# A change to a kernel

A Trainium2 kernel in Tile. Each change is traced through the code before it is run; then its result is given, and at the end why.

## The inputs

From the reference program:

~~~python
D_MODEL = 1024
BATCH = 1
SEQ = 512
DEPTH = 2
CHUNK = 64
HEAD_DIM = 64
SWA_HEADS = 8
SWA_KV_HEADS = 2
SWA_GROUP = SWA_HEADS // SWA_KV_HEADS
SWA_WINDOW = 128
SWA_WIN_CHUNKS = (SWA_WINDOW + CHUNK - 1) // CHUNK
RWKV_HEADS = 4
RWKV_W_RANK = 64
RWKV_A_RANK = 64
RWKV_G_RANK = 128
RWKV_GN_EPS = 64e-5
FOX_HEADS = 4
FOX_BLOCK = 128
DSA_HEADS = 4
IDX_HEADS = 4
IDX_DIM = 64
DSA_TOPK_MAX = 256
DSA_BLOCK = 128
D_FF = 2816
N_EXPERTS = 8
TOP_K = 2
D_FF_EXPERT = 1408
N_DENSE = (DEPTH + 1) // 2
N_MOE = DEPTH // 2
N_BRANCHES = 4
DN_ALPHA = (2 * DEPTH) ** 0.25
DN_BETA = (8 * DEPTH) ** -0.25
LN_EPS = 1e-5
ATTN_SCALE = HEAD_DIM ** -0.5
IDX_SCALE = IDX_DIM ** -0.5
IDX_W_SCALE = IDX_HEADS ** -0.5
SWA_Q = SWA_HEADS * HEAD_DIM
SWA_KV = SWA_KV_HEADS * HEAD_DIM
RWKV_W = RWKV_HEADS * HEAD_DIM
FOX_W = FOX_HEADS * HEAD_DIM
DSA_W = DSA_HEADS * HEAD_DIM
MIX_WIDTHS = (SWA_Q, RWKV_W, FOX_W, DSA_W)
MIX_WIDTH = SWA_Q + RWKV_W + FOX_W + DSA_W
D_IN = sum(IN_GROUPS)
~~~

The reference program's inputs, by name, type and shape:

~~~text
x: float32 [1, 512, 1024]
w_in: float32 [2, 1024, 7368]
swa_sinks: float32 [2, 8]
rwkv_mu: float32 [2, 1024]
rwkv_w0: float32 [2, 256]
rwkv_w_up: float32 [2, 64, 256]
rwkv_a0: float32 [2, 256]
rwkv_a_up: float32 [2, 64, 256]
rwkv_g_up: float32 [2, 128, 256]
rwkv_k_k: float32 [2, 256]
rwkv_k_a: float32 [2, 256]
rwkv_r_k: float32 [2, 4, 64]
rwkv_gn_g: float32 [2, 256]
rwkv_gn_b: float32 [2, 256]
fox_f_bias: float32 [2, 4]
gate_bias: float32 [2, 4, 1024]
w_branch: float32 [2, 1280, 1024]
w_out: float32 [2, 1024, 1024]
ln_g: float32 [2, 2, 1024]
ln_b: float32 [2, 2, 1024]
ffn_w1: float32 [1, 1024, 2816]
ffn_w3: float32 [1, 1024, 2816]
ffn_w2: float32 [1, 2816, 1024]
router_w: float32 [1, 1024, 8]
router_b: float32 [1, 8]
exp_w1: float32 [1, 8, 1024, 1408]
exp_w3: float32 [1, 8, 1024, 1408]
exp_w2: float32 [1, 8, 1408, 1024]
~~~

## The kernel

This version passes the check below. Parts that the changes do not touch are left out, as marked.

~~~python
import math
from contextlib import ExitStack
import numpy as np
import concourse.bass as bass
import concourse.tile as tile
from concourse import mybir
F32 = mybir.dt.float32
F32R = mybir.dt.float32r
BF16 = mybir.dt.bfloat16
I32 = mybir.dt.int32
AF = mybir.ActivationFunctionType
OP = mybir.AluOpType
AX = mybir.AxisListType
PSUM = bass.MemoryType.PSUM
P = 128
T = 512
D = 1024
KB = D // P
TB = T // P
FF = 2816
FB = FF // P
NE = 8
FE = 1408
EB = FE // P
C = 64
NCH = T // C
# ... lines 27 to 31 left out
TAGS = dict(rw=26, qk=10, o=12, pt=7, v=4, x=8, lc=4)
WBUFS = (2, 3)
MBUFS = dict(wraw=4, whi=3, wlo=3)
NS = 160
# ... lines 36 to 38 left out
PTAGS = dict(mm=3, s=1, t=1, o=1, r=1, y=1)
VC_SWA, VC_FOX, VC_F, VC_DSA, VC_WI = 0, 128, 384, 388, 452
NVC = 456
class Net:
# ... lines 43 to 49 stand in the diff
        self.pp = ctx.enter_context(tc.tile_pool(name="pp", bufs=2, space=PSUM))
        with tc.tile_pool(name="tmpc", bufs=1) as tp:
            self.consts(tp)
        self.scope = ctx.enter_context(ExitStack())
        self.vec = self.scope.enter_context(tc.tile_pool(name="vec", bufs=1))
        self.sp = self.scope.enter_context(tc.tile_pool(name="sp", bufs=2))
        self.rf = self.scope.enter_context(tc.tile_pool(name="rf", bufs=1))
# ... lines 57 to 61 left out
    def bt(self, tag, dt=F32):
        return self.rf.tile([P, T], dt, name="bt_" + tag, tag=tag, bufs=TAGS[tag])
    def raw(self):
        return self.wp.tile([P, 1024], F32, name="wraw", tag="wraw", bufs=WBUFS[0])
    def split(self, src, n, tag="w"):
# ... lines 67 to 69 left out
        shp = src.shape
# ... lines 71 to 74 left out
        with self.tc.high_priority():
            nc.scalar.copy(h, src)
            nc.vector.tensor_sub(l, src, h.bitcast(F32))
        return h, l
    def load_w(self, src, k, n):
        raw = self.raw()[:, :k * n].rearrange("p (k c) -> p k c", k=k)
        with self.tc.high_priority():
            self.nc.sync.dma_start(raw, src.rearrange("(k p) c -> p k c", p=P))
        return self.split(raw, k * n)
    def mm3(self, ps, wh, wl, xh, xl, start, stop):
        mm = self.nc.tensor.matmul
        mm(ps, wh, xh, start=start, stop=False)
        mm(ps, wh, xl, start=False, stop=False)
        mm(ps, wl, xh, start=False, stop=stop)
    def consts(self, tp):
# ... lines 90 to 92 left out
        nc.gpsimd.affine_select(self.ident, self.ident, pattern=[[1, P]], base=0, channel_multiplier=-1,
# ... lines 94 to 102 left out
        nc.gpsimd.affine_select(self.m_causal, self.m_causal, pattern=[[-1, P]], base=0, channel_multiplier=1,
# ... lines 104 to 106 left out
        nc.gpsimd.affine_select(self.tri, self.tri, pattern=[[1, P]], base=0, channel_multiplier=-1,
# ... lines 108 to 114 left out
        for half in range(2):
            s = selt[32 * half:32 * half + 32]
            nc.gpsimd.affine_select(s, s, pattern=[[1, 4]], base=0, channel_multiplier=-1,
# ... lines 118 to 125 left out
        for par in range(2):
            for r in range(2):
                s = self.m_rw[64 * r:64 * r + 64, par, :]
                ac = 0 if par == 0 else 1
                for cb in range(2):
                    strict = cb == ac
                    sub = s[:, 64 * cb:64 * cb + 64]
                    nc.gpsimd.affine_select(sub, sub, pattern=[[1, 64]], base=-1 if strict else 0,
                                            channel_multiplier=-1, compare_op=OP.is_ge, fill=0.0)
# ... lines 135 to 146 left out
        nc.gpsimd.iota(ii, pattern=[[0, 1]], base=0, channel_multiplier=1)
        nc.gpsimd.iota(jj, pattern=[[1, 64]], base=0, channel_multiplier=0)
# ... lines 149 to 161 left out
        for l in range(6):
            nc.vector.tensor_scalar(t, jqf[:, 0, l], -1.0, 1.0, op0=OP.mult, op1=OP.add)
# ... lines 164 to 167 left out
        nc.vector.tensor_scalar(t, iqf[:, 0, 0:1].to_broadcast([P, 64]), -1.0, 1.0, op0=OP.mult, op1=OP.add)
# ... lines 169 to 175 left out
    def load_x(self, src):
        self.x = []
        for tb in range(TB):
            xt = [self.bt(self.xtag), self.bt(self.xtag)]
            for h in range(2):
                self.nc.sync.dma_start(xt[h], src[tb * P:(tb + 1) * P, h * 512:(h + 1) * 512])
# ... lines 182 to 185 left out
    def new_xt(self):
        self.xh = self.xp.tile([P, KB, T], F32R, name="xh", tag="xh")
        self.xl = self.xp.tile([P, KB, T], F32R, name="xl", tag="xl")
    def transpose_x(self, tb, tags=("mm", "s")):
        nc = self.nc
        ts = slice(tb * P, (tb + 1) * P)
        for hf in range(2):
# ... lines 193 to 196 left out
            h = self.xh[:, hf * 4:hf * 4 + 4, ts]
            nc.scalar.copy(h, p3)
            nc.vector.tensor_sub(self.xl[:, hf * 4:hf * 4 + 4, ts], p3, h.bitcast(F32))
    def ln_consts(self, layer, which):
        nc = self.nc
        out = []
        for n in ("ln_g", "ln_b"):
            t = [self.bt(self.ctag), self.bt(self.ctag)]
            for h in range(2):
                nc.sync.dma_start(t[h], self.I[n][layer, which:which + 1, h * 512:(h + 1) * 512].to_broadcast([P, 512]))
            out.append(t)
        return out
    def stats(self, tb, half):
        if half == 0:
            self.st[tb] = self.sp.tile([P, 2, 6], F32, name="bst", tag="bst", bufs=4)
        self.nc.vector.bn_stats(self.st[tb][:, half], self.x[tb][half])
    def layer_norm(self, tb, g, b, spread=False):
# ... lines 214 to 218 left out
        nc.vector.tensor_scalar(rs, mv[:, 1:2], 1e-5, None, op0=OP.add)
        nc.gpsimd.tensor_tensor(rs, rs, self.mhalf[:, 0:1], op=OP.pow)
        if spread:
            nm = self.sp.tile([P, 1], F32, name="nm", tag="nm", bufs=2)
            nc.vector.scalar_tensor_tensor(nm, mv[:, 0:1], -1.0, rs, op0=OP.mult, op1=OP.mult)
# ... lines 224 to 230 stand in the diff
        for h in range(2):
            nc.vector.scalar_tensor_tensor(x[h], x[h], rs, b[h], op0=OP.mult, op1=OP.add)
    def load_vecs(self, layer):
        nc, I = self.nc, self.I
        rows = self.bt("pt")[0:64, 0:P]
        self.vo = {}
        r = 0
        nc.vector.memset(rows, 0.0)
        for name, src in (("mu", I["rwkv_mu"][layer]), ("w0", I["rwkv_w0"][layer]), ("a0", I["rwkv_a0"][layer]),
# ... lines 240 to 242 left out
            n = src.shape[0] // P
            nc.sync.dma_start(rows[r:r + n, :], src.rearrange("(n p) -> n p", p=P))
# ... lines 245 to 247 left out
        nc.tensor.transpose(pt[:, 0:64], rows, self.ident[0:64, 0:64])
# ... lines 249 to 253 left out
        nc.vector.tensor_scalar(self.V1[:, m:m + 8], self.V[:, m:m + 8], -1.0, 1.0, op0=OP.mult, op1=OP.add)
# ... lines 255 to 267 left out
    def vcol(self, name, g, half=False):
        t = self.V1 if half else self.V
# ... lines 270 to 279 left out
    def proj_b(self, layer, *pieces):
        h, l = self.load_cols(layer, pieces)
        ps = self.ps("mm")
        for k in range(KB):
            self.mm3(ps, h[:, k], l[:, k], self.xh[:, k], self.xl[:, k], k == 0, k == KB - 1)
# ... lines 285 to 320 left out
    def v_proj(self, layer):
        nc, I = self.nc, self.I
        accs = [self.ps(t) for t in ("s", "t", "o", "mm")]
        w = I["w_in"][layer]
        for q in range(4):
# ... lines 326 to 332 left out
            for kk in range(2):
                k = q * 2 + kk
                for tb in range(TB):
                    ts = slice(tb * P, (tb + 1) * P)
                    a = accs[tb][:, :NVC]
                    xh, xl = self.xh[:, k, ts], self.xl[:, k, ts]
# ... lines 339 to 342 left out
        for tb in range(TB):
# ... lines 344 to 431 left out
        for tb in range(TB):
# ... lines 433 to 442 left out
        for tb in range(TB):
# ... lines 444 to 517 left out
    def rwkv_prep(self, g, r, k, wa, th, bonus):
# ... lines 519 to 527 left out
        for tb in range(TB):
# ... lines 529 to 536 left out
        for tb in range(TB):
# ... lines 538 to 541 left out
        ps = self.ps("r")
        nc.tensor.matmul(ps, self.wa_up[0:64, gs], th[0:64], start=True, stop=True)
        lw = self.bt("rw")
        nc.scalar.activation(lw, ps, AF.Tanh, scale=0.5, bias=self.vcol("w0", g, True))
        nc.vector.tensor_scalar(lw, lw, -0.5 * c, -0.5 * c, op0=OP.mult, op1=OP.add)
        ps = self.ps("r")
        nc.tensor.matmul(ps, self.wa_up[64:128, gs], wa[64:128], start=True, stop=True)
        a = self.bt("rw")
        nc.scalar.activation(a, ps, AF.Tanh, scale=0.5, bias=self.vcol("a0", g, True))
        nc.vector.tensor_scalar(a, a, 0.5, 0.5, op0=OP.mult, op1=OP.add)
        L, e_cur = self.bt("rw"), self.bt("rw")
        for tb in range(TB):
# ... lines 554 to 567 left out
        for q in range(2):
            for par in range(2):
                rows = slice(64 * par, 64 * par + 64)
# ... lines 571 to 576 left out
        for tb in range(TB):
# ... lines 578 to 581 left out
    def rwkv(self, layer, pr):
# ... lines 583 to 603 left out
        for tb in range(TB):
# ... lines 605 to 610 left out
            for half in range(2):
                src = slice(64 * half, 64 * half + 64)
# ... lines 613 to 623 left out
        for c0 in (0, 4):
# ... lines 625 to 627 left out
            for c1 in (c0, c0 + 2):
                am = []
                for par in range(2):
                    rows = slice(64 * par, 64 * par + 64)
# ... lines 632 to 655 left out
            def each(fn):
                ps = self.ps("r")
                for i in range(8):
                    for par in range(2):
                        rows = slice(64 * par, 64 * par + 64)
# ... lines 661 to 670 left out
            for j in range(2):
                for par in range(2):
                    rows = slice(64 * par, 64 * par + 64)
# ... lines 674 to 686 left out
            for ch in range(c0, c0 + 4):
                ps = self.ps("r")
                for g in range(2):
                    for par in range(2):
                        rows = slice(64 * par, 64 * par + 64)
# ... lines 692 to 698 left out
                for g in range(2):
                    i = (ch - c0) * 2 + g
                    for par in range(2):
                        rows = slice(64 * par, 64 * par + 64)
# ... lines 703 to 711 left out
            for tb in (c0 // 2, c0 // 2 + 1):
                yps = self.ps("y")
                for half in range(2):
# ... lines 715 to 719 left out
                    for g in range(2):
                        for par in range(2):
                            rows = slice(64 * par, 64 * par + 64)
# ... lines 723 to 727 left out
                    for g in range(2):
                        for par in range(2):
                            rows = slice(64 * par, 64 * par + 64)
# ... lines 731 to 737 left out
                    if ch < NCH - 1:
# ... lines 739 to 741 left out
                        for g in range(2):
                            for par in range(2):
                                rows = slice(64 * par, 64 * par + 64)
# ... lines 745 to 751 left out
                        for par in range(2):
                            rows = slice(64 * par, 64 * par + 64)
# ... lines 754 to 786 left out
        ps = self.proj_b(layer, (GATE0 + i * D + c * P, P))
# ... lines 788 to 791 left out
    def merge(self, layer):
        tc, nc, I = self.tc, self.nc, self.I
# ... lines 794 to 802 left out
        for n, (name, i, nkb, r0) in enumerate(order):
            wb = I["w_branch"][layer, r0:r0 + nkb * P, :]
            oh = [self.o[(name, k)][0] for k in range(nkb)]
# ... lines 806 to 831 left out
            self.sp = self.rf = self.ctx.enter_context(tc.tile_pool(name="mp", bufs=1))
        self.proj_a(lambda k0, nk, c0: I["w_out"][layer, k0 * P:(k0 + nk) * P, c0:c0 + 512], KB,
                    lambda k, ts: (mh[k][:, ts], ml[k][:, ts]), layer, 0)
    def proj_a(self, wsrc, nk, lhs, layer, which):
# ... lines 836 to 844 left out
        def take(tb, half, acc):
            xs = self.x[tb][half]
            nc.vector.scalar_tensor_tensor(xs, xs, ALPHA, acc, op0=OP.mult, op1=OP.add)
            self.stats(tb, half)
        for half in range(2):
            accs = [self.ps(t) for t in ("s", "t", "o", "mm")]
            late = []
            for k0 in range(0, nk, 2):
                m = min(2, nk - k0)
                h, l = self.load_w(wsrc(k0, m, half * 512), m, 512)
                if half and k0 >= nk - 2 * WBUFS[1]:
# ... lines 856 to 860 left out
            for tb in range(TB):
                for k, h, l in late:
                    mm(accs[tb], k, tb, h, l)
                with self.hot():
                    take(tb, half, accs[tb])
                if half:
# ... lines 867 to 873 left out
        self.xsrc = self.xs[layer * 2 + which]
# ... lines 875 to 881 left out
    def after(self, layer, which, tb):
        self.store_x(tb, self.xs[layer * 2 + which])
# ... lines 884 to 890 left out
    def hidden(self, w1, w3, nf):
        nc = self.nc
        gh, gl = [], []
        for f in range(nf):
                pss = []
                for w in (w1, w3):
                    h, l = self.load_w(w[:, f * P:(f + 1) * P], KB, P)
                    ps = self.ps("mm")
                    for k in range(KB):
                        self.mm3(ps, h[:, k], l[:, k], self.xh[:, k], self.xl[:, k], k == 0, k == KB - 1)
# ... lines 901 to 905 left out
                nc.scalar.copy(a, s)
# ... lines 907 to 911 left out
        I = self.I
        gh, gl = self.hidden(I["ffn_w1"][0], I["ffn_w3"][0], FB)
        self.proj_a(lambda k0, nk, c0: I["ffn_w2"][0, k0 * P:(k0 + nk) * P, c0:c0 + 512], FB,
                    lambda k, ts: (gh[k][:, ts], gl[k][:, ts]), 0, 1)
    def moe_raw(self):
        i = self.nraw = getattr(self, "nraw", -1) + 1
# ... lines 918 to 923 stand in the diff
    def moe_split(self, src, hi=None, lo=None):
        nc = self.nc
        if hi is None:
            i = self.nsp = getattr(self, "nsp", -1) + 1
            hi = self.alt("whi", i, WBUFS[1], F32R)
            lo = self.alt("wlo", i, WBUFS[1], F32R)
        n = src.shape[-1]
        with self.tc.high_priority():
            nc.scalar.copy(hi[:, :n], src)
            nc.vector.tensor_sub(lo[:, :n], src, hi[:, :n].bitcast(F32))
        return hi, lo
    def route_begin(self):
        nc, I, mp = self.nc, self.I, self.rf
# ... lines 937 to 940 left out
        it = lambda name, shape, pat, base, cm: (mp.tile([P] + shape, F32, name=name), pat, base, cm)
        self.num = {}
        for name, n, pat, base, cm in (("e", NE, [[1, NE]], 0, 0), ("s", NS, [[1, NS]], 0, 0),
                                       ("t", TB, [[P, TB]], 0, 1)):
            t = mp.tile([P, n], F32, name="num_" + name)
            nc.gpsimd.iota(t, pattern=pat, base=base, channel_multiplier=cm, allow_small_or_imprecise_dtypes=True)
            self.num[name] = t
        new = lambda name, shape: mp.tile([P] + shape, F32, name=name)
        self.tris = mp.tile([P, P], BF16, name="tris")
        nc.vector.memset(self.tris, 1.0)
        nc.gpsimd.affine_select(self.tris, self.tris, pattern=[[1, P]], base=-1, channel_multiplier=-1,
# ... lines 952 to 954 left out
        self.sb = mp.tile([P, NS], BF16, name="num_sb")
        nc.vector.tensor_scalar(self.sb, self.num["s"], 1.0, None, op0=OP.add)
        self.pb = mp.tile([P, TB, 3], BF16, name="num_pb")
        nc.vector.memset(self.pb[:, :, 2], 1.0)
        nc.gpsimd.iota(self.pb[:, :, 0], pattern=[[0, TB]], base=0, channel_multiplier=1,
                       allow_small_or_imprecise_dtypes=True)
        nc.gpsimd.iota(self.pb[:, :, 1], pattern=[[1, TB]], base=0, channel_multiplier=0,
                       allow_small_or_imprecise_dtypes=True)
        self.top = new("top", [TB, 8])
        self.idx = mp.tile([P, TB, 8], mybir.dt.uint32, name="idx")
        self.idf = new("idf", [TB, 2])
        self.oh = new("oh", [2, TB, NE])
        self.M = mp.tile([P, TB, NE], BF16, name="M")
        self.cum = new("cum", [TB, NE])
        self.rank = new("rank", [TB, NE])
    def route_tb(self, tb):
        nc, mp = self.nc, self.rf
        xT = mp.tile([P, KB, P], F32, name="xT", tag="xg", bufs=2)
        for hf in range(2):
# ... lines 974 to 977 left out
            (nc.vector.tensor_copy if hf else nc.scalar.copy)(xT[:, hf * 4:hf * 4 + 4], p3)
        ps = self.ps("r")
# ... lines 980 to 986 left out
        for j in range(2):
            nc.vector.tensor_scalar(self.oh[:, j, tb], self.num["e"], self.idf[:, tb, j:j + 1], None, op0=OP.is_equal)
        nc.vector.tensor_add(self.M[:, tb], self.oh[:, 0, tb], self.oh[:, 1, tb])
        ps = self.ps("y")
# ... lines 991 to 993 left out
        nc.vector.scalar_tensor_tensor(self.rank[:, tb], ps[:, 0:NE], 1.0, self.M[:, tb], op0=OP.add, op1=OP.mult)
    def dispatch(self):
        nc, mp = self.nc, self.rf
        ps = self.ps("o")
        self.tok = mp.tile([P, 10], I32, name="tok")
# ... lines 999 to 1001 left out
        def number(a, b):
            nc.vector.tensor_scalar(tf[:, a:b], p2[:, a:b, 1], float(P), None, op0=OP.mult)
            nc.vector.tensor_add(self.tok[:, a:b], tf[:, a:b], p2[:, a:b, 0])
        for e in range(NE):
            oh = mp.tile([P, TB, NS], BF16, name="ohs", tag="ohs", bufs=3)
            for tb in range(TB):
                nc.vector.tensor_scalar(oh[:, tb], self.sb, self.rank[:, tb, e:e + 1], None, op0=OP.is_equal)
            for tb in range(TB):
                nc.tensor.matmul(p2[:, e], oh[:, tb, 0:P], self.pb[:, tb], start=tb == 0, stop=tb == TB - 1,
                                 skip_group_check=True)
            r = 32 * (e % 4)
            for tb in range(TB):
                nc.tensor.matmul(p2[r:r + 32, 8 + e // 4], oh[:, tb, P:NS], self.pb[:, tb], start=tb == 0,
# ... lines 1015 to 1020 left out
                number(8, 9)
                self.more_tokens(0)
            if e == 7:
                number(4, 8)
# ... lines 1025 to 1032 stand in the diff
    def tokens(self, e):
        nc = self.nc
        g = self.gather(self.xsrc, self.tok[:, e:e + 1], "xg")
        self.turn_rows(g, e % 2)
    def turn_rows(self, g, i):
        nc = self.nc
        for hf in range(2):
            pt = self.ps("ry"[hf])
            for j in range(4):
                nc.tensor.transpose(pt[:, j * P:(j + 1) * P], g[:, (hf * 4 + j) * P:(hf * 4 + j + 1) * P], self.ident)
            p3 = pt.rearrange("p (a b) -> p a b", a=4)
            h = self.xe[:, i, 0, hf * 4:hf * 4 + 4]
            nc.scalar.copy(h, p3)
            nc.vector.tensor_sub(self.xe[:, i, 1, hf * 4:hf * 4 + 4], p3, h.bitcast(F32))
    def more_tokens(self, q):
        nc = self.nc
        g = self.gather(self.xsrc, self.tok[:, 8 + q:9 + q], "xo")
        self.xo = self.rf.tile([P, KB, P], F32, name="xo", tag="xo", bufs=1)
        for hf in range(2):
# ... lines 1052 to 1055 left out
            (nc.vector.tensor_copy if hf else nc.scalar.copy)(self.xo[:, hf * 4:hf * 4 + 4], p3)
# ... lines 1057 to 1059 left out
    def mm3x(self, ps, ah, al, wh, wl, start, stop):
        mm = self.nc.tensor.matmul
        mm(ps, ah, wh, start=start, stop=False)
        mm(ps, ah, wl, start=False, stop=False)
        mm(ps, al, wh, start=False, stop=stop)
# ... lines 1065 to 1074 left out
    def preload(self, n):
        mp = self.rf
        for i in range(n):
            k0, j = i // 2 * 2, i % 2
            raw, hi, lo = [mp.tile([P, 1024], F32 if t == "wraw" else F32R, name="m" + t, tag="m" + t, bufs=MBUFS[t])
                           for t in ("wraw", "whi", "wlo")]
            raw, _ = self.load_up(0, 0, k0, j, raw)
            self.pre[(0, 0, k0, j)] = raw, self.moe_split(raw, hi, lo)
    def up(self, e, c):
        nc, I = self.nc, self.I
# ... lines 1085 to 1088 left out
        xh, xl = self.xe[:, e % 2, 0], self.xe[:, e % 2, 1]
        for k0 in range(0, KB, 2):
            raws = []
            for j, ps in enumerate((pa, pb)):
# ... lines 1093 to 1095 left out
                for i in range(2):
                    k = k0 + i
                    a, b = h[:, i * n:(i + 1) * n], l[:, i * n:(i + 1) * n]
                    mm(ps[:, :n], xh[:, k], a, start=k == 0, stop=False)
                    mm(ps[:, :n], xh[:, k], b, start=False, stop=False)
                    mm(ps[:, :n], xl[:, k], a, start=False, stop=k == KB - 1)
# ... lines 1102 to 1107 left out
        g = self.rf.tile([P, 512], F32, name="g", tag="g", bufs=3)
        with self.tc.high_priority():
            nc.scalar.activation(g[:, :n], pa[:, :n], AF.Silu)
            nc.vector.tensor_mul(g[:, :n], g[:, :n], pb[:, :n])
            go = self.rf.tile([P, 512], F32, name="go", tag="go", bufs=2)
            nc.scalar.copy(go[:, :n], po[:, :n])
        return g, go, c, n
    def turn_main(self, g, c, n, gt):
# ... lines 1116 to 1122 left out
        with self.tc.high_priority():
            nc.scalar.copy(h, p3)
            nc.vector.tensor_sub(gt[:, 1, c * 4:c * 4 + nb], p3, h.bitcast(F32))
    def turn(self, st):
        nc = self.nc
        g, go, c, n = st
# ... lines 1129 to 1132 left out
        for j in range(nb):
            nc.tensor.matmul(pt[:, j * 64:(j + 1) * 64], go[:, j * P:(j + 1) * P], self.ident64, start=True, stop=True)
# ... lines 1135 to 1139 left out
    def new_gT(self):
        self.gT = (self.rf.tile([P, 2, EB, P], F32R, name="gt", tag="gt", bufs=2),
                   self.rf.tile([P, EB, 32], F32, name="gto", tag="gto", bufs=2))
    def down(self, e, gT):
        nc, I = self.nc, self.I
        mm = nc.tensor.matmul
# ... lines 1146 to 1151 stand in the diff
                raw = self.moe_raw()
                with self.tc.high_priority():
                    nc.sync.dma_start(raw, I["exp_w2"][0, e, f * P:(f + 1) * P, :])
                h, l = self.moe_split(raw)
                for hf, ps in enumerate((p0, p1)):
# ... lines 1157 to 1160 left out
                raws.append(raw)
            for f, raw in zip(fs, raws):
                for hf in range(2):
                    q = 32 * (2 * (f % 2) + hf)
# ... lines 1165 to 1170 stand in the diff
        with self.tc.high_priority():
            nc.scalar.copy(y[:, 0:512], p0)
            nc.vector.tensor_copy(y[:, 512:], p1)
            nc.gpsimd.dma_start(self.Y[e * P:(e + 1) * P, :], y)
            nc.scalar.copy(yo, po)
        return yo
    def down_more(self, e, yo):
        nc = self.nc
        ps = self.ps("y")
        nc.tensor.matmul(ps[0:64], self.ident64, yo, start=True, stop=True)
        ys = self.rf.tile([64, 512], F32, name="ys", tag="ys", bufs=2)
        nc.vector.tensor_copy(ys, ps[0:64])
        r = (NE - 1) * P + 32 * e
        for hf in range(2):
            nc.gpsimd.dma_start(self.Y[r:r + 32, hf * 512:(hf + 1) * 512], ys[32 * hf:32 * hf + 32])
    def rest(self, dp):
        tc, nc, I, mp = self.tc, self.nc, self.I, self.rf
        mm = nc.tensor.matmul
        new = lambda name, shape, dt=F32: mp.tile([P] + shape, dt, name=name)
        nt = NE * NR
        ps = self.ps("r")
        for b in range(TB):
            mm(ps[:, 0:NE], self.ones2, self.M[:, b], start=b == 0, stop=b == TB - 1)
        cnt = new("cnt", [NE])
        nc.vector.tensor_copy(cnt, ps[:, 0:NE])
        mx = new("cmax", [1])
        nc.vector.tensor_reduce(mx, cnt, op=OP.max, axis=AX.X)
        mxi = new("cmaxi", [1], I32)
        nc.vector.tensor_copy(mxi, mx)
        most = nc.values_load(mxi[0:1, 0:1], min_val=0, max_val=T)
        with tc.If(most > NS):
            num = mp.tile([P, T], F32, name="num_f", tag="g", bufs=3)
            nc.gpsimd.iota(num, pattern=[[1, T]], base=0, channel_multiplier=0, allow_small_or_imprecise_dtypes=True)
            need = new("need", [NE, NR])
            for j in range(NR):
                nc.vector.tensor_scalar(need[:, :, j], cnt, float(-NS - P * j), None, op0=OP.add)
            nc.vector.tensor_scalar(need, need, 0.0, None, op0=OP.max)
            needi = new("needi", [NE, NR], I32)
            nc.vector.tensor_copy(needi, need)
            d_need = dp.tile([1, nt], I32, name="d_need")
            nc.sync.dma_start(d_need, needi[0:1].rearrange("p e j -> p (e j)"))
            tk = self.ps("y")
            for e in range(NE):
                for j in range(NR):
                    oh = mp.tile([P, TB, P], F32, name="ohr", tag="go", bufs=2)
                    nc.vector.scalar_tensor_tensor(oh[:, :, 0:P], num[:, None, 0:P].to_broadcast([P, TB, P]),
                                                   float(1 + NS + P * j),
                                                   self.rank[:, :, e:e + 1].to_broadcast([P, TB, P]), op0=OP.add,
                                                   op1=OP.is_equal)
                    q = e * NR + j
                    for b in range(TB):
                        mm(tk[:, q:q + 1], oh[:, b, 0:P], self.num["t"][:, b:b + 1], start=b == 0, stop=False,
                           skip_group_check=True)
                        mm(tk[:, q:q + 1], oh[:, b, 0:P], self.ones, start=False, stop=b == TB - 1,
                           skip_group_check=True)
            tf = new("tf", [nt])
            nc.vector.tensor_scalar(tf, tk[:, 0:nt], -1.0, None, op0=OP.add)
            t0 = new("t0", [nt])
            nc.vector.tensor_scalar(t0, tf, 0.0, None, op0=OP.max)
            ti = new("ti", [nt], I32)
            nc.vector.tensor_copy(ti, t0)
            d_tf = dp.tile([nt, P], F32, name="d_tf")
            d_ti = dp.tile([nt, P], I32, name="d_ti")
            nc.sync.dma_start(d_tf.rearrange("q p -> p q"), tf)
            nc.sync.dma_start(d_ti.rearrange("q p -> p q"), ti)
            cw = new("cw", [NE, TB])
            c1 = new("cw1", [NE])
            for b in range(TB):
                nc.vector.tensor_scalar(cw[:, :, b], self.oh[:, 0, b], self.wt[:, b, 0:1], None, op0=OP.mult)
                nc.vector.tensor_scalar(c1, self.oh[:, 1, b], self.wt[:, b, 1:2], None, op0=OP.mult)
                nc.vector.tensor_add(cw[:, :, b], cw[:, :, b], c1)
            d_cw = dp.tile([NE, P, TB], F32, name="d_cw")
            nc.sync.dma_start(d_cw.rearrange("e p b -> p e b"), cw)
            with tc.For_i(0, NE, 1) as e:
                with tc.For_i(0, NR, 1) as j:
                    q = e * NR + j
                    nd = new("nd", [1], I32)
                    nc.sync.dma_start(nd[0:1], d_need[:, bass.ds(q, 1)])
                    left = nc.values_load(nd[0:1, 0:1], min_val=0, max_val=T)
                    with tc.If(left > 0):
                        self.rest_tile(e, q, d_tf, d_ti, d_cw, num)
    def rest_tile(self, e, q, d_tf, d_ti, d_cw, num):
        tc, nc, I, mp = self.tc, self.nc, self.I, self.rf
        mm = nc.tensor.matmul
        new = lambda name, shape, dt=F32: mp.tile([P] + shape, dt, name=name)
        tf, ti, cw = new("q_tf", [1]), new("q_ti", [1], I32), new("q_cw", [TB])
        nc.sync.dma_start(tf, d_tf[bass.ds(q, 1), :].rearrange("o p -> p o"))
        nc.sync.dma_start(ti, d_ti[bass.ds(q, 1), :].rearrange("o p -> p o"))
        nc.sync.dma_start(cw, d_cw[bass.ds(e, 1)].rearrange("o p b -> p (o b)"))
        self.turn_rows(self.gather(self.xsrc, ti, "xg"), 0)
        xh, xl = self.xe[:, 0, 0], self.xe[:, 0, 1]
        gt = mp.tile([P, 2, EB, P], F32R, name="gt", tag="gt", bufs=2)
        for c in range(3):
            n = min(512, FE - c * 512)
            cs = slice(c * 512, c * 512 + n)
            pa, pb, _ = self.triple()
            for w, ps in ((I["exp_w1"], pa), (I["exp_w3"], pb)):
                for k0 in range(0, KB, 2):
# ... lines 1269 to 1274 left out
                    for i in range(2):
                        k = k0 + i
                        a, b = h[:, i * n:(i + 1) * n], l[:, i * n:(i + 1) * n]
                        self.mm3x(ps[:, :n], xh[:, k], xl[:, k], a, b, k == 0, k == KB - 1)
# ... lines 1279 to 1282 left out
        p0, p1, _ = self.triple()
        for f in range(EB):
# ... lines 1285 to 1287 left out
            for hf, ps in enumerate((p0, p1)):
                hs = slice(hf * 512, (hf + 1) * 512)
                self.mm3x(ps, gt[:, 0, f], gt[:, 1, f], h[:, hs], l[:, hs], f == 0, f == EB - 1)
        y = mp.tile([P, D], F32, name="yr", tag="yr", bufs=2)
        nc.scalar.copy(y[:, 0:512], p0)
        nc.vector.tensor_copy(y[:, 512:], p1)
        oh = mp.tile([P, T], F32, name="go", tag="go", bufs=2)
        nc.vector.tensor_scalar(oh, num, tf, None, op0=OP.is_equal)
        for b in range(TB):
            for hf in range(2):
                ps = self.ps("ry"[hf])
                mm(ps, oh[:, b * P:(b + 1) * P], y[:, hf * 512:(hf + 1) * 512], start=True, stop=True)
                xs = self.x[b][hf]
                nc.vector.scalar_tensor_tensor(xs, ps, cw[:, b:b + 1], xs, op0=OP.mult, op1=OP.add)
    def slots(self):
        nc, mp = self.nc, self.rf
        new = lambda name, shape: mp.tile([P] + shape, F32, name=name)
        off = new("off", [NE])
        nc.vector.tensor_scalar(off, self.num["e"], 32.0 - P, float((NE - 2) * P), op0=OP.mult, op1=OP.add)
        s = new("slot", [TB, NE])
        t = new("slot_t", [TB, NE])
        keep = new("keep", [TB, NE])
        bc = lambda a: a[:, None].to_broadcast([P, TB, NE])
        nc.vector.tensor_scalar(keep, self.cum, float(NS), None, op0=OP.is_lt)
        nc.vector.memset(keep[:, :, NE - 1:NE], 0.0)
        nc.vector.scalar_tensor_tensor(s, bc(self.num["e"]), float(P), self.cum, op0=OP.mult, op1=OP.add)
        nc.vector.scalar_tensor_tensor(t, self.cum, float(P), bc(off), op0=OP.is_ge, op1=OP.mult)
        nc.vector.tensor_add(s, s, t)
        nc.vector.tensor_mul(s, s, keep)
        sf = new("slot_f", [2, TB])
        kp = new("slot_k", [2, TB])
        for j in range(2):
            nc.vector.tensor_mul(t, self.oh[:, j], s)
            nc.vector.tensor_reduce(sf[:, j], t, op=OP.add, axis=AX.X)
            nc.vector.tensor_mul(t, self.oh[:, j], keep)
            nc.vector.tensor_reduce(kp[:, j], t, op=OP.add, axis=AX.X)
        self.slot = mp.tile([P, 2, TB], I32, name="slot_i")
        nc.vector.tensor_copy(self.slot, sf)
        wt = self.wt = new("wt", [TB, 2])
        top = self.top
        nc.vector.tensor_sub(wt[:, :, 1], top[:, :, 1], top[:, :, 0])
        nc.scalar.activation(wt[:, :, 1], wt[:, :, 1], AF.Exp)
        nc.vector.tensor_scalar(wt[:, :, 0], wt[:, :, 1], 1.0, None, op0=OP.add)
        nc.vector.reciprocal(wt[:, :, 0], wt[:, :, 0])
        nc.vector.tensor_mul(wt[:, :, 1], wt[:, :, 1], wt[:, :, 0])
        self.wk = new("wk", [TB, 2])
        nc.vector.tensor_mul(self.wk, wt, kp.rearrange("p j t -> p t j"))
        self.wl = new("wl", [TB])
        t2 = new("wl2", [TB])
# ... lines 1337 to 1351 stand in the diff
        nc.gpsimd.iota(num, pattern=[[1, T]], base=0, channel_multiplier=0, allow_small_or_imprecise_dtypes=True)
        ido = mp.tile([P, 2], F32, name="ido")
        nc.vector.memset(ido, -1.0)
        for h in range(2):
            for i in range(2):
                r = 32 * (2 * i + h)
                nc.vector.tensor_copy(ido[r:r + 32, h:h + 1], self.own[96:128, 9:10])
        self.ohl = []
        for n, col in enumerate((self.own[:, NE - 1:NE], ido[:, 0:1], ido[:, 1:2])):
            t = mp.tile([P, T], F32R, name="ohl", tag="g", bufs=3)
            nc.vector.tensor_scalar(t, num, col, None, op0=OP.is_equal)
            self.ohl.append(t)
    def last(self, pss, g, b):
        nc, mp = self.nc, self.rf
        mm = nc.tensor.matmul
        hl = []
        for n, ps in enumerate(pss):
            t = mp.tile([P, 2, 512], F32R, name="yl", tag="xg" if n == 2 else "yr", bufs=2)
            nc.scalar.copy(t[:, 0], ps)
# ... lines 1371 to 1373 left out
        for tb in range(TB):
            ts = slice(tb * P, (tb + 1) * P)
            for half in range(2):
                ps = self.ps(tags[tb * 2 + half])
                a, o = self.ohl[0][:, ts], self.ohl[1 + half][:, ts]
                mm(ps, a, hl[half][:, 0], start=True, stop=False)
                mm(ps, a, hl[half][:, 1], start=False, stop=False)
                mm(ps, o, hl[2][:, 0], start=False, stop=False)
                mm(ps, o, hl[2][:, 1], start=False, stop=True)
                xs = self.x[tb][half]
                nc.vector.scalar_tensor_tensor(xs, ps, self.wl[:, tb:tb + 1], xs, op0=OP.mult, op1=OP.add)
                self.stats(tb, half)
            self.layer_norm(tb, g, b, spread=True)
            self.store_x(tb, self.out)
    def moe(self, dp):
        nc, I, mp = self.nc, self.I, self.rf
        self.xe = self.xp.tile([P, 2, 2, KB, P], F32R, name="xe", tag="xh")
        with self.hot():
            self.dispatch()
        for tb in range(TB):
            for half in range(2):
                nc.scalar.mul(self.x[tb][half], self.x[tb][half], ALPHA)
        self.slots()
        self.preload(PRE)
# ... lines 1398 to 1426 stand in the diff
                self.new_gT()
        self.last(yo, g, b)
def build(tc, I, out, taps=None, stage=99):
    with ExitStack() as ctx:
        n = Net(tc, I, out, ctx, taps)
        dp = ctx.enter_context(tc.tile_pool(name="dp", bufs=1, space=bass.MemoryType.DRAM))
        n.xs = [dp.tile([T, D], F32, name=f"xs{i}") for i in range(3)]
        n.Y = dp.tile([(NE - 1) * NS, D], F32, name="Y")
        n.xsrc = I["x"][0]
        n.load_x(n.xsrc)
        n.new_xt()
        for tb in range(TB):
            n.transpose_x(tb)
        n.mixer(0)
# ... lines 1441 to 1446 left out
        n.moe(dp)
# ... lines 1448 to 1450 left out
def kernel(**inputs):
# ... lines 1452 to 1459 left out
    out = nc.dram_tensor("out_0_dram", (1, T, D), F32, kind="ExternalOutput").ap()
# ... lines 1461 to 1464 left out
~~~

## The check

Each version is built for the chip and then run in the instruction-level simulator with its race detector on. The run must end, and the outputs must be finite and agree with the reference within bounds. A version can fail by a data race, a semaphore race, a deadlock, NaN or inf, wrong values, a read of memory that it has not written, or a refusal by the build. The simulator fills memory that was never written with NaN and refuses most reads of bytes that still belong to an earlier tile. Tile gives a tile its slot at its first write; tiles of one tag take their slots in the order in which the code first writes them, while other ready work may be reordered; a deadlock over slots is found when the kernel is built.

## Change 1, to the kernel above

~~~diff
--- before.py
+++ after.py
@@ -43,7 +43,7 @@
     def __init__(self, tc, I, out, ctx, taps=None):
         self.tc, self.nc, self.I, self.out, self.taps = tc, tc.nc, I, out, taps or {}
         self.ctx, self.xtag, self.ctag, self.st, self.pre = ctx, "pt", "v", {}, {}
-        self.common = False
+        self.common, self.ring = False, None
         self.const = ctx.enter_context(tc.tile_pool(name="const", bufs=1))
         self.xp = ctx.enter_context(tc.tile_pool(name="xp", bufs=1))
         self.wp = ctx.enter_context(tc.tile_pool(name="wp", bufs=2))
@@ -224,7 +224,7 @@
             for h in range(2):
                 nc.scalar.activation(x[h], x[h], AF.Identity, scale=rs, bias=nm)
                 nc.vector.tensor_mul(x[h], x[h], g[h])
-                nc.gpsimd.tensor_add(x[h], x[h], b[h])
+                (nc.vector if h or tb == TB - 1 else nc.gpsimd).tensor_add(x[h], x[h], b[h])
             return
         for h in range(2):
             nc.vector.scalar_tensor_tensor(x[h], x[h], mv[:, 0:1], g[h], op0=OP.subtract, op1=OP.mult)
@@ -918,6 +918,10 @@
         return self.alt("wraw", i, WBUFS[0], F32)
     def alt(self, tag, i, nb, dt):
         n = nb + MBUFS[tag]
+        if tag == "wraw" and self.ring is not None and not self.common:
+            i %= n + 4
+            if i >= n:
+                return self.ring[:, i - n]
         if self.common or i % n < nb:
             return self.wp.tile([P, 1024], dt, name=tag, tag=tag, bufs=nb)
         return self.rf.tile([P, 1024], dt, name="m" + tag, tag="m" + tag, bufs=MBUFS[tag])
@@ -1025,8 +1029,9 @@
                 number(9, 10)
         nc.vector.tensor_scalar(tf, p2[:, :, 2], -1.0, None, op0=OP.add)
         nc.vector.tensor_add(self.own, tf, self.tok)
-    def gather(self, src, col, name):
-        t = self.rf.tile([P, D], F32, name=name, tag="xg", bufs=2)
+    def gather(self, src, col, name, t=None):
+        if t is None:
+            t = self.rf.tile([P, D], F32, name=name, tag="xg", bufs=2)
         self.nc.gpsimd.indirect_dma_start(out=t, out_offset=None, in_=src,
                                           in_offset=bass.IndirectOffsetOnAxis(ap=col, axis=0))
         return t
@@ -1146,6 +1151,9 @@
         gt, gto = gT
         p0, p1, po = self.triple()
         for f0 in range(0, EB, 2):
+            if e == NE - 1 and f0 in (2, 6):
+                self.take_rows(f0 // 4 + 1)
+                self.ask_rows(f0 // 4 + 2)
             fs = range(f0, min(EB, f0 + 2))
             raws = []
             for f in fs:
@@ -1165,6 +1173,7 @@
                     mm(po[q:q + 32], gto[:, f], raw[:, hf * 512:(hf + 1) * 512], start=f < 2, stop=f >= EB - 2,
                        skip_group_check=True)
         if e == NE - 1:
+            self.take_rows(TB - 1)
             return p0, p1, po
         y = self.rf.tile([P, D], F32, name="yr", tag="yr", bufs=2)
         yo = self.rf.tile([P, 512], F32, name="yo", tag="yo", bufs=1)
@@ -1337,15 +1346,18 @@
         nc.vector.tensor_mul(self.wl, self.oh[:, 0, :, NE - 1], wt[:, :, 0])
         nc.vector.tensor_mul(t2, self.oh[:, 1, :, NE - 1], wt[:, :, 1])
         nc.vector.tensor_add(self.wl, self.wl, t2)
-    def take_rows(self):
-        nc = self.nc
-        for tb in range(TB):
+    def ask_rows(self, *tbs):
+        self.ring = None
+        for tb in tbs:
             for j in range(2):
-                t = self.gather(self.Y, self.slot[:, j, tb:tb + 1], "yg")
+                self.gather(self.Y, self.slot[:, j, tb:tb + 1], "yg", self.yg[:, tb % 2 * 2 + j])
+    def take_rows(self, *tbs):
+        for tb in tbs:
+            for j in range(2):
                 for half in range(2):
                     xs = self.x[tb][half]
-                    nc.vector.scalar_tensor_tensor(xs, t[:, half * 512:(half + 1) * 512], self.wk[:, tb, j:j + 1], xs,
-                                                   op0=OP.mult, op1=OP.add)
+                    self.nc.gpsimd.scalar_tensor_tensor(xs, self.yg[:, tb % 2 * 2 + j, half * 512:(half + 1) * 512],
+                                                        self.wk[:, tb, j:j + 1], xs, op0=OP.mult, op1=OP.add)
     def last_begin(self):
         nc, mp = self.nc, self.rf
         num = mp.tile([P, T], F32, name="num_t", tag="go", bufs=2)
@@ -1398,29 +1410,32 @@
         self.common = True
         self.rest(dp)
         self.common = False
+        self.ring = self.yg = self.xp.tile([P, 4, D], F32, name="ring", tag="xl")
         self.new_gT()
         st = self.up(0, 0)
         for e in range(NE):
             gT = self.gT
             self.turn(st)
+            if e > 0:
+                self.down_more(e - 1, yo)
             if e + 1 < NE:
                 self.tokens(e + 1)
             for c in (1, 2):
                 st = self.up(e, c)
                 if c == 1:
-                    if e > 0:
-                        self.down_more(e - 1, yo)
                     self.turn(st)
+                    if e == NE - 1:
+                        self.ask_rows(0)
+                        g, b = self.ln_consts(1, 1)
             last = st
             if e == 3:
                 self.more_tokens(1)
             if e + 1 < NE:
                 st = self.up(e + 1, 0)
-            else:
-                self.take_rows()
-                g, b = self.ln_consts(1, 1)
             self.turn(last)
             if e == NE - 1:
+                self.take_rows(0)
+                self.ask_rows(1)
                 self.last_begin()
             yo = self.down(e, gT)
             if e + 1 < NE:
~~~

### Trace

1. The diff, hunk by hunk.
- `__init__`: adds `self.ring = None`.
- `layer_norm`, spread branch: the bias add goes to VectorE for h = 1 or tb = 3, and stays on GpSimd otherwise.
- `alt`: for tag "wraw", with a ring set and `common` false, the index is taken modulo n + 4, and the top four values return `self.ring[:, i - n]`.
- `gather`: gains an optional destination `t`.
- `down`: for e = 7, calls take/ask at f0 = 2 and 6, and a last take before the return.
- `take_rows`/`ask_rows`: gathers of Y go into `self.yg` slices; the accumulation into x goes to GpSimd.
- `moe`: ring tile [P, 4, D] F32 with tag "xl" in `xp`; `down_more` moves ahead of `tokens`; `ln_consts`, ask and take are moved.

2. Does the ring fit its slot? `new_xt` gives tag "xl" the shape [P, KB, T] in F32R: 8 × 512 × 4 = 16384 bytes per partition. The ring is 4 × 1024 × 4 = 16384 bytes. The pool has `bufs=1`, so the tag does not grow. Space is unchanged.

3. Who still reads the old xl when the ring is first written? `moe` places `xe` on tag "xh" and takes its tokens from `self.xsrc` through `gather`. No printed line after that point reads `self.xl`. The ring takes its slot at its first write, after the release of the old xl, and all printed accessors of xl (`mm3` in projections, `v_proj`, `hidden`, `transpose_x`) precede it in code. Other uses of "xl" in unprinted mixer lines also come before `moe`. No cycle follows from the printed lines.

4. The index in `alt`. n = WBUFS[0] + MBUFS["wraw"] = 2 + 4 = 6, so i is taken modulo 10. Values 0 and 1 go to `wp`, 2 to 5 to `rf` (i % 6 ≥ 2), and 6 to 9 to ring slices 0 to 3. The slice `self.ring[:, i - n]` is [P, 1024], the shape of the tiles it replaces, and F32. "whi" and "wlo" fail the tag test, so F32R operands never land in the F32 ring. While `rest` runs, `self.ring` is still None and `common` is true.

5. Ring reuse. Raw 36 and raw 46 share slice 0. These are accesses to one live tile, and Tile tracks the overlapping write after read, so the second DMA waits for the split and the small matmuls that read the first. Can a raw be needed after its slice is rewritten in code order? In `down`, `raws` holds at most two entries before their po matmuls; `up` appends for the two weights per k0. Ten places separate equal indices. Preloaded raws are separate "mwraw" tiles whose consumer `up(0, 0)` comes before later laps. Nothing circular appears here.

6. After `ask_rows(0)` the ring is None and indices go modulo 6. The jump may repeat a tag out of rhythm, but each call allocates a fresh tile of its tag in code order, and `raws` holds at most two entries before their matmuls, so likely only a wait results. Raws already in ring slices belong to `up(7, 1)` or before, and their reads were issued in code before the gathers. The gather into slices 0 and 1 is ordered after those reads as overlapping accesses.

7. Gather and take by hand, e = 7.
- c = 1: ask(0) writes yg 0, 1.
- After `turn(last)`: take(0) reads 0, 1; ask(1) writes 2, 3.
- f0 = 2: 2 // 4 = 0, so take(1) reads 2, 3 and ask(2) writes 0, 1.
- f0 = 6: 6 // 4 = 1, so take(2) reads 0, 1 and ask(3) writes 2, 3.
- End: take(3) reads 2, 3.

EB = 11, so f0 runs 0, 2, 4, 6, 8, 10 and both trigger values occur. Each tb is asked once and taken once, and every rewrite follows the take of the same pair. The index `tb % 2 * 2 + j` stays in 0 to 3.

8. Is Y complete at ask(0)? `down(e)` writes rows e·128 to e·128 + 127 for e = 0 to 6, rows 0 to 895. `down_more(e)` writes 896 + 32e onward, up to 896 + 192 + 31 = 1119 for e = 6. Y has 7 × 160 = 1120 rows. `down_more(6)` now runs at the top of e = 7, ahead of c = 1, so all writes stand in code before the first gather. The Trainium skill's DMA page says that one queue does not order a DMA's read after another's write; here the wait comes from Tile's tracking of DRAM tile Y, which the gather reads as `in_=src`. Expert 7 slots are zeroed by `keep`, giving row 0, which is written.

9. The moved `down_more`. It reads `yo`, set by `yo = self.down(e, gT)` in the previous trip; at e = 0 the guard skips it. It takes one "y" PSUM tile and copies it to `ys` before `turn_rows` asks for "r" and "y". The "y" user is closed within the function, so the one slot is freed by a VectorE copy that depends on nothing later. Could `yo`, with one buffer, be overwritten first? The next `down` comes later and waits for this read.

10. Accumulation on GpSimd. Operands are `xs`, a yg slice of 512 and the [P, 1] column of `wk`: all SBUF and F32, and no PSUM is touched, which the Trainium skill's PSUM rules demand for that engine. GpSimd already runs two-input and pow operations here; the skill does not say whether the fused scalar-tensor form is refused there, so a small build risk stays. Result order: `last` adds to the same x by VectorE after `take_rows(3)`, a tracked dependence. The sums are the same terms as before, each j added in the same order.

11. Can the GpSimd queue block itself? Take(0) waits for gathers of ask(0), earlier on that queue; these wait for Y writes and old ring reads, all earlier in code. Take(1) inside `down` waits only for ask(1). PE in `down` needs no result of the takes. No loop closes.

12. `ln_consts(1, 1)` moved earlier: four `ctag` tiles. Their earlier users are finished layer norms, and the ones printed between the old and new places use tags "g", "go" and the weight tags. Which tag `ctag` names by then is in unprinted lines. `g, b` are bound at e = 7 before `last` reads them.

13. The "xg" tag loses the yg tiles, leaving `yl` for n = 2: 4096 bytes, as `gather`'s own tile. In `layer_norm` the VectorE add reads SBUF x and b in full-partition tiles, so both start in quadrant 0.

14. Weighing. No step reached a fault. The riskiest new access is the gather into ring slices that held weights a moment before; it is closed by the ring being one tile with every weight read issued before `ask_rows(0)`, and each later rewrite follows its `take_rows`. The remaining doubts are the GpSimd fused instruction and the unprinted tags. The change is expected to pass.

Verdict before the run: it passes the check (chance of passing: 84 in 100).

### Result

The version was refused by the build.

~~~text
ValueError: I-18981: Engine Pool is invalid for TensorScalarPtr instruction. Must be DVE. A scalar_tensor_tensor runs only on the Vector engine (DVE), and the compiler refuses the program. Use nc.vector.scalar_tensor_tensor
  line 1477, in kernel: build(tc, args, out[0])
  line 1462, in build: n.moe(dp)
  line 1437, in moe: self.take_rows(0)
  line 1359, in take_rows: self.nc.gpsimd.scalar_tensor_tensor(xs, self.yg[:, tb % 2 * 2 + j, half * 512:(half + 1) * 512],
~~~

## Trying a fix

The message says that `scalar_tensor_tensor`, emitted as a TensorScalarPtr instruction, is invalid on engine Pool and must run on DVE. Its call chain ends at line 1359 in `take_rows`, reached from line 1437 of `moe`, `self.take_rows(0)` in trip e = 7. The change rewrote that call from `nc.vector` to `self.nc.gpsimd`. Step 10 left this as a small build risk and did not settle it. The repair can supply an engine that accepts the fused form. Moving the one call back to VectorE covers all four takes. A GpSimd multiply by the `wk` column might meet the same TensorScalarPtr limit, so splitting the operation is less certain. No other printed GpSimd call uses the fused form; the remaining ones are `tensor_tensor`, `tensor_add`, selects, iotas and DMAs.

~~~diff
--- before.py
+++ after.py
@@ -1357,5 +1357,5 @@
                 for half in range(2):
                     xs = self.x[tb][half]
-                    self.nc.gpsimd.scalar_tensor_tensor(xs, self.yg[:, tb % 2 * 2 + j, half * 512:(half + 1) * 512],
+                    self.nc.vector.scalar_tensor_tensor(xs, self.yg[:, tb % 2 * 2 + j, half * 512:(half + 1) * 512],
                                                         self.wk[:, tb, j:j + 1], xs, op0=OP.mult, op1=OP.add)
     def last_begin(self):
~~~

The version before the change built the same fused operation on VectorE with these operand types, so the refusal goes. No space or tile is added. VectorE now waits for gathers inside `down`, but each gather waits only for Y writes, ring reads and takes that stand earlier in code, so no cycle appears. What could remain is a fault the refusal hid, in the ring, the early `ln_consts` or an unprinted tag. Chance of passing: 86 in 100.

The patched version passed the check.

The run confirms the cause: the patched version passed the check; it was not run on a chip. The patch cures the fault and gives up only the move of the accumulation to GpSimd; the ring and the staged gathers stay. The forecast's "each gather waits only for Y writes, ring reads and takes" is too narrow: a gather also needs its index column in `self.slot`, written earlier in `slots`.

## Why change 1 failed

The deciding rule comes from the message: the build accepts the fused scalar-tensor form on VectorE alone, whatever the operand shapes, slots or order. Before the change, `take_rows` issued it on `nc.vector`, and that choice of engine kept the call legal. The patch restores it, and the terms and their order in each sum stay the same.

On a chip. The build refuses this version, so no program exists and nothing reaches a chip.

The trace in hindsight. Step 10 went wrong. It met the right line and wrote that GpSimd "already runs two-input and pow operations here", then left the fused form as a "small build risk". Those operations are `nc.gpsimd.tensor_tensor` and `nc.gpsimd.tensor_add`, different instructions, so they say nothing for `scalar_tensor_tensor`. Operand memory was checked; legality of the instruction on the engine was set aside.

The printed kernel gave a hint: every `scalar_tensor_tensor` in it is on `nc.vector`, while `nc.gpsimd` appears with `affine_select`, `iota`, `tensor_tensor`, `tensor_add` and indirect or plain DMAs. That pattern does not prove the rule, but it should have put this line first. Step 14 instead named the gather into the ring as the riskiest access.

Step 13 is also loose: besides `yl`, tag "xg" still serves `xT` and the gathers in `tokens`, `more_tokens` and `rest_tile`. Step 11 is too narrow as well: the gathers also wait for `self.slot`, and take(1) also waits for `self.wk` and for the earlier writes of `self.x`; these all stand earlier in code, so no loop closes through them. The counts in steps 2, 4, 7 and 8 hold when recounted.

To carry over. When a change moves an instruction from `nc.vector` to `nc.gpsimd`, check that this exact instruction is allowed on Pool. Other two-input operations on that engine are no evidence, and a `scalar_tensor_tensor` is refused there.
